# A change to a kernel

A Trainium2 kernel in Tile. Each change is traced through the code before it is run; then its result is given, and at the end why.

## The inputs

From the reference program:

~~~python
D_MODEL = 1024
BATCH = 1
SEQ = 256
DEPTH = 1
CHUNK = 64
CONV_DIM = D_MODEL
CONV_WIDTH = 31
GLA_HEADS = 4
GLA_DK = D_MODEL // 2
GLA_DV = D_MODEL
GLA_HK = GLA_DK // GLA_HEADS
GLA_HV = GLA_DV // GLA_HEADS
GATE_RANK = 16
GATE_TAU = 16.0
N_GROUPS = 8
EXPERTS_PER_GROUP = 8
N_EXPERTS = N_GROUPS * EXPERTS_PER_GROUP
TOP_K = 2
D_EXPERT = D_MODEL // 2
MOE_BLOCK = 128
LN_EPS = 1e-5
RMS_EPS = 1e-6
DEEPNORM_ALPHA = (2.0 * DEPTH) ** 0.25
DEEPNORM_BETA = (8.0 * DEPTH) ** -0.25
IN_SPLITS = (CONV_DIM, CONV_DIM, GLA_DK, GLA_DK, GLA_DV, GLA_DV, GATE_RANK, D_MODEL, D_MODEL)
D_IN_PROJ = sum(IN_SPLITS)
PLE_DIM = 256
EPS = 1e-6
LRU_WIDTH = 1024
LRU_BLOCKS = 8
LRU_BLOCK = LRU_WIDTH // LRU_BLOCKS
LRU_CONV = 4
LRU_C = 8.0
N_HEADS = 8
HEAD_DIM = 128
N_KV_HEADS = 2
GROUP = N_HEADS // N_KV_HEADS
ATTN_WIDTH = N_HEADS * HEAD_DIM
KV_WIDTH = N_KV_HEADS * HEAD_DIM
IDX_HEADS = 8
IDX_DIM = 64
TOPK_MAX = 256
Q_BLOCK = 128
N_BUCKETS = 32
MAX_DISTANCE = 128
D_FF = 3072
def setup_inputs(seed=0):
    out = dict(first_inputs(seed))
    for name, value in second_inputs(seed + 1).items():
        if name != "x":
            out[name + "_2"] = value
    return out
def setup_inputs(seed=0):
    import zlib
    import numpy as np
    out = dict(_drawn_inputs(seed))
    spreads = {}
    factors = {'b_in': 3.885,
     'conv_b': 3.681,
     'conv_ln_g': 2.86,
     'conv_ln_b': 5.34,
     'b_conv_out': 4.132,
     'b_gate_up': 3.554,
     'gla_norm_g': 3.708,
     'b_router_group': 6.873,
     'b_router_expert': 7.423,
     'lru_conv_b_2': 4.165,
     'lru_ba_2': 64.0,
     'lru_bx_2': 43.147,
     'q_norm_2': 8.0,
     'k_norm_2': 8.0,
     'ffn_conv_b_2': 8.0,
     'ple_norm_2': 7.568}
    for name, (base, spread) in spreads.items():
        noise = np.random.default_rng([zlib.crc32(name.encode()), seed]).standard_normal(out[name].shape)
        drawn = base * np.exp(spread * noise) if base else spread * noise
        out[name] = __import__('jax').numpy.asarray(drawn.astype(out[name].dtype))
    for name, factor in factors.items():
        out[name] = (out[name] * factor).astype(out[name].dtype)
    return out
~~~

## The kernel

This version passes the check below. Parts that the changes do not touch are left out, as marked.

~~~python
import math
from contextlib import ExitStack
import numpy as np
import concourse.bass as bass
import concourse.tile as tile
from concourse import mybir
F32 = mybir.dt.float32
F32R = mybir.dt.float32r
I32 = mybir.dt.int32
U32 = mybir.dt.uint32
AF = mybir.ActivationFunctionType
ALU = mybir.AluOpType
AX = mybir.AxisListType
PSUM = bass.MemoryType.PSUM
T = 256
D = 1024
P = 128
KC = D // P
NT = T // P
ALPHA = 2.0 ** 0.25
LN_EPS = 1e-5
RMS_EPS = 1e-6
CW = 31
N_EXP = 64
CAP = 32
N_BLK = 15
N_RING = (4, 9, 4)
def _wT(w):
    n = w.shape[1]
    return np.ascontiguousarray(w.reshape(8, P, n // 256, 256).transpose(2, 1, 0, 3)).reshape(-1, P, 2048)
def _wK(w):
    k, n = w.shape
    return np.ascontiguousarray(w.reshape(k // 512, 4, P, n // 512, 512).transpose(3, 0, 2, 1, 4)).reshape(-1, P, 2048)
def _pcol(v):
    v = np.asarray(v)
    lead = int(np.prod(v.shape[:-1])) if v.ndim > 1 else 1
    a = v.reshape(lead, -1, P)
    return a.transpose(2, 1, 0).reshape(P, -1)
VEC = {}
ROW = {}
CON = {}
def _pack(spec, parts):
    off = 0
    for name, n in parts:
        spec[name] = (off, n)
        off += n
    return off
NVEC = _pack(VEC, [
# ... lines 49 to 53 left out
NROW = _pack(ROW, [
    ("b_k", 512), ("b_v", 1024), ("b_out", 1024),
    ("ln1_g", 1024), ("ln1_b", 1024), ("ln2_g", 1024), ("ln2_b", 1024),
    ("mix_norm", 1024), ("ffn_norm", 1024), ("ple_norm", 1024),
])
NCON = _pack(CON, [("ident", 128), ("sl", 128), ("su", 128), ("cind", 2), ("iota", 64), ("causal", 128), ("buck", 384)])
# ... lines 60 to 66 left out
    def put(name, a):
        o, n = CON[name]
        c[:, o:o + n] = a
# ... lines 70 to 83 left out
def layout(inp):
# ... lines 85 to 90 left out
    def col(n):
        return w_in[:, OFF1[n][0]:OFF1[n][1]]
    def b1(n):
        return g["b_in"][0][OFF1[n][0]:OFF1[n][1]]
# ... lines 95 to 113 left out
    w2 = g["w_in_2"][0]
    lx, lg, qq, kk, vv, qi, ki, wi, ga, gb = np.split(w2, np.cumsum([1024, 1024, 1024, 256, 256, 512, 64, 8, 1024])[:9], axis=1)
    ga, lb = _wT(ga), _wT(g["w_lru_br_2"][0])
    parts = [_wT(lx), _wK(np.concatenate([kk, vv], 1)), _wT(qq), _wT(qi), _wT(lg),
             ga[0:2], lb[0:2], ga[2:4], lb[2:4], _wT(gb), _wT(g["w_attn_br_2"][0]), _wK(g["w_out_2"][0])]
    up = _wT(g["w_up_2"][0])
    for i in range(12):
# ... lines 121 to 141 left out
    out["vec"] = np.ascontiguousarray(np.concatenate([_pcol(vec[n]) for n in VEC], 1))
    row = {
        "b_k": b1("k"), "b_v": b1("v"), "b_out": g["b_out"][0],
        "ln1_g": g["ln1_g"][0], "ln1_b": g["ln1_b"][0],
        "ln2_g": g["ln2_g"][0], "ln2_b": g["ln2_b"][0],
        "mix_norm": g["mix_norm_2"][0], "ffn_norm": g["ffn_norm_2"][0], "ple_norm": g["ple_norm_2"][0],
    }
    out["row"] = np.ascontiguousarray(np.concatenate([row[n] for n in ROW])[None, :])
    out["con"] = consts()
    return out
class Builder:
    def __init__(self, tc, I, ctx, probe=None):
        self.tc, self.nc, self.I = tc, tc.nc, I
# ... lines 155 to 158 left out
        pool = lambda **k: ctx.enter_context(tc.tile_pool(**k))
        self.cpool = pool(name="cpool", bufs=1)
        self.ring = pool(name="ring", bufs=N_RING[0])
        self.small = pool(name="small", bufs=2)
        self.psum = pool(name="psum", bufs=8, space=PSUM)
        self.vec = self.cpool.tile([P, NVEC], F32, tag="vec", name="vec")
        self.con = self.cpool.tile([P, NCON], F32, tag="con", name="con")
        self.ones = self.cpool.tile([P, P], F32, tag="ones", name="ones")
        self.mhalf = self.cpool.tile([P, 8], F32, tag="mhalf", name="mhalf")
        self.x1 = self.cpool.tile([P, NT, D], F32, tag="x1", name="x1")
        self.acc = self.cpool.tile([P, NT, D], F32, tag="acc", name="acc")
        self.gain = self.cpool.tile([P, D], F32, tag="gain", name="gain")
        self.rb = self.cpool.tile([P, 8, T], F32, tag="rb", name="rb")
    def nm(self, s):
        self.n += 1
        return f"{s}_{self.n}"
    def t(self, pool, shape, tag, dt=F32, bufs=None):
        kw = {} if bufs is None else {"bufs": bufs}
        return pool.tile(shape, dt, tag=tag, name=self.nm(tag), **kw)
    def ps(self):
        return self.t(self.psum, [P, 512], "ps")
    def v(self, name, i=0, n=1):
        o, _ = VEC[name]
        return self.vec[:, o + i:o + i + n]
    def c(self, name):
        o, n = CON[name]
        return self.con[:, o:o + n]
    def row(self, pool, name, tag=None, n=None, bufs=None):
        o, w = ROW[name]
        t = self.t(pool, [P, w], tag or name, bufs=bufs)
        self.nc.sync.dma_start(t, self.I["row"][0:1, o:o + w].to_broadcast([P, w]))
        return t
    def spread_row(self, pool, name):
        nc = self.nc
        o, w = ROW[name]
        t = self.t(pool, [P, w], name)
        nc.scalar.dma_start(t[0:1, :], self.I["row"][0:1, o:o + w])
        for c in range(0, w, 512):
            ps = self.ps()
            nc.tensor.matmul(ps, self.ones[0:1, :], t[0:1, c:c + 512], start=True, stop=True)
            nc.scalar.copy(t[:, c:c + 512], ps)
        return t
    def load_gain(self, name):
        o, w = ROW[name]
        self.nc.sync.dma_start(self.gain, self.I["row"][0:1, o:o + w].to_broadcast([P, w]))
    def load(self, src, pool=None):
        w = self.t(pool or self.ring, [P, 2048], "w")
        self.nc.sync.dma_start(w, src)
        return w
    def next_w(self):
        self.wi += 1
        return self.load(self.W[self.wi - 1])
    def pump(self, n=None):
        if n is None:
            while self.fg or self.bg:
                (self.fg or self.bg).pop(0)()
            return
        if self.fg:
            self.fg.pop(0)()
        for _ in range(min(n, len(self.bg))):
            self.bg.pop(0)()
    def split(self, src, shape, pool, tag="hl"):
        nc = self.nc
        hi = self.t(pool, shape, tag + "h", F32R, bufs=3)
        lo = self.t(pool, shape, tag + "l", F32R, bufs=2)
        nc.scalar.copy(hi, src)
        nc.vector.tensor_tensor(lo, src, hi.bitcast(F32), ALU.subtract)
        self.pump(self.npump)
        return hi, lo
    def split_psum(self, hi, lo, ps):
        self.nc.scalar.copy(hi, ps)
        self.nc.vector.tensor_tensor(lo, ps, hi.bitcast(F32), ALU.subtract)
# ... lines 231 to 266 left out
    def rpow(self, out, src, scale, eps):
        n = out.shape[-1]
        t = self.t(self.small, [P, n], "rp")
        self.nc.vector.tensor_scalar(t, src, scale, eps, ALU.mult, ALU.add)
        self.nc.gpsimd.tensor_tensor(out, t, self.mhalf[:, :n], ALU.pow)
    def ln_stats(self, st, t, c, y):
        self.nc.vector.bn_stats(st[:, t, c, :], y)
    def layer_norm(self, st, t, y, out, g, b):
        nc = self.nc
        mv = self.t(self.small, [P, 2], "bmv")
        nc.vector.bn_aggr(mv, st[:, t].rearrange("p a b -> p (a b)"))
        rs = self.t(self.small, [P, 1], "brs")
        self.rpow(rs, mv[:, 1:2], 1.0, LN_EPS)
        for c in range(2):
            cs = slice(c * 512, (c + 1) * 512)
            nc.vector.scalar_tensor_tensor(out[:, cs], y[:, cs], mv[:, 0:1], g[:, cs], ALU.subtract, ALU.mult)
        for c in range(2):
            cs = slice(c * 512, (c + 1) * 512)
            nc.vector.scalar_tensor_tensor(out[:, cs], out[:, cs], rs, b[:, cs], ALU.mult, ALU.add)
    def setup(self):
        nc, I = self.nc, self.I
        cp = self.cpool
        self.wsm = self.t(cp, [P, KC, 88], "wsm")
        self.rel = self.t(cp, [32, 8], "rel")
        nc.scalar.dma_start(self.wsm, I["wsm"].rearrange("p (k c) -> p k c", k=KC))
        nc.scalar.dma_start(self.vec, I["vec"])
        nc.scalar.dma_start(self.con, I["con"])
        nc.scalar.dma_start(self.rel, I["rel"])
        nc.vector.memset(self.ones, 1.0)
        nc.vector.memset(self.mhalf, -0.5)
    def block1(self):
        nc, I, tc = self.nc, self.I, self.tc
        self.W, self.wi = I["w1"], 0
        ident = self.c("ident")
        with ExitStack() as es:
            self.hl = es.enter_context(tc.tile_pool(name="hl1", bufs=3, side="right"))
            late = es.enter_context(tc.tile_pool(name="late", bufs=2, side="right"))
            front = es.enter_context(ExitStack())
            s = front.enter_context(tc.tile_pool(name="s1", bufs=5))
            g4 = front.enter_context(tc.tile_pool(name="g4", bufs=1))
            def s8(shape, dt=F32):
                return self.t(s, shape, "s", dt)
            def q4(shape, dt=F32):
                return self.t(g4, shape, "q", dt, bufs=7)
            def e2(shape):
                return self.t(g4, shape, "e", bufs=2)
            self.nq = 7
            xt = self.t(self.ring, [P, 2048], "w")
            nc.sync.dma_start(xt, I["xT"])
            xtv = xt.rearrange("p (k t) -> p k t", k=KC)
# ... lines 317 to 337 left out
            def dec1():
                for t in range(NT):
                    ps = self.ps()
                    lps.append(ps)
                    nc.tensor.matmul(ps, fl[0:17, t * P:(t + 1) * P], gup[0:17, 0:512], start=True, stop=True)
                    nc.scalar.activation(ed[:, t, :], ps, AF.Abs)
                nc.scalar.activation(ed, ed, AF.Exp, scale=-1.0)
            def dec2():
                nc.scalar.activation(ed, ed, AF.Ln, bias=1.0)
                for t in range(NT):
                    nc.vector.scalar_tensor_tensor(la[:, t, :], lps[t], 0.0, ed[:, t, :], ALU.min, ALU.subtract)
                self.probe("la", la)
            def dec3():
                for t in range(NT):
                    ps = self.ps()
                    nc.tensor.matmul(ps, self.c("sl"), la[:, t, :], start=True, stop=True)
                    nc.scalar.activation(ed[:, t, :], ps, AF.Exp, scale=1.0 / 16.0)
            def dec4():
                ps = self.ps()
                psd = ps[:, 0:16].rearrange("p (h n) -> p h n", h=4)
                for h in range(4):
                    for t in range(NT):
                        nc.tensor.matmul(psd[:, h, 2 * t:2 * t + 2], la[:, t, h * P:(h + 1) * P], self.c("cind"), start=True, stop=True)
                nc.scalar.activation(dec, psd, AF.Exp, scale=1.0 / 16.0)
# ... lines 362 to 365 left out
            def conv(m):
                for j in reversed(range(CW)):
                    wj = self.vec[:, cw + m * CW + j:cw + m * CW + j + 1]
                    d = CW - 1 - j
                    a = acc[:, m, d:]
                    if d == 0:
                        self.bg.append(lambda a=a, wj=wj: nc.vector.tensor_scalar(
                            a, u[:, m, :], wj, self.v("conv_b", m), ALU.mult, ALU.add))
                    else:
                        self.bg.append(lambda a=a, wj=wj, d=d: nc.vector.scalar_tensor_tensor(
                            a, u[:, m, :T - d], wj, a, ALU.mult, ALU.add))
            pa = {}
            def ev_g(j, o):
                sg = e2([P, 2, T])
                for i in range(2):
                    m = 2 * j + i
                    nc.scalar.activation(sg[:, i, :], o[:, i, :], AF.Sigmoid, bias=self.v("b_g", m))
                    nc.vector.scalar_tensor_tensor(u[:, m, :], pa[j][:, i, :], self.v("b_a", m), sg[:, i, :], ALU.add, ALU.mult)
                    conv(m)
# ... lines 385 to 388 left out
            kt = q4([P, NT, 512])
            bk = self.row(g4, "b_k", "e", bufs=2)
            def ev_k(t, o):
                nc.vector.tensor_tensor(kt[:, t, :], o, bk, ALU.add)
                nc.vector.tensor_tensor(kt[:, t, :], kt[:, t, :], ed[:, t, :], ALU.mult)
            self.proj_tok(2, xh, xl, ev_k)
            qt = q4([P, 4, T])
            def ev_q(j, o):
                for i in range(2):
                    m = 2 * j + i
                    nc.scalar.activation(qt[:, m, :], o[:, i, :], AF.Identity, bias=bqs[:, m:m + 1], scale=128.0 ** -0.5)
            self.proj_T(2, xh, xl, ev_q)
            rT = s8([P, 8, T])
            def ev_r(j, o):
                for i in range(2):
                    m = 2 * j + i
                    nc.scalar.activation(rT[:, m, :], o[:, i, :], AF.Silu, bias=self.v("b_r", m))
                    nc.scalar.activation(rT[:, m, :], rT[:, m, :], AF.Copy, scale=self.v("gla_g", m))
            self.proj_T(4, xh, xl, ev_r)
            vt = self.x1
            bv = self.row(g4, "b_v", "q", bufs=7)
            for c in range(2):
                cs = slice(c * 512, (c + 1) * 512)
                self.proj_tok(2, xh, xl, lambda t, o: nc.vector.tensor_tensor(vt[:, t, cs], o, bv[:, cs], ALU.add))
            oh, ol = self.t(late, [P, 8, T], "m", F32R), self.t(late, [P, 8, T], "m", F32R)
            states, pso, rso = [], {}, {}
            def state(n):
# ... lines 416 to 447 left out
            def outT(t, hp):
                og = e2([P, 512])
                for i in range(2):
                    nc.scalar.activation(og[:, i * 256:(i + 1) * 256], pso[t, hp][:, i * 256:(i + 1) * 256], AF.Copy,
                                         scale=rso[t][:, 2 * hp + i:2 * hp + i + 1])
                ps = self.ps()
                for i in range(4):
                    nc.tensor.transpose(ps[:, i * P:(i + 1) * P], og[:, i * P:(i + 1) * P], ident)
                fs, ts = slice(4 * hp, 4 * hp + 4), slice(t * P, (t + 1) * P)
                y = e2([P, 4, P])
                nc.vector.tensor_tensor(y, ps.rearrange("p (i t) -> p i t", i=4), rT[:, fs, ts], ALU.mult)
                self.split_psum(oh[:, fs, ts], ol[:, fs, ts], y)
            self.fg += [lambda: state(0), lambda: state(1), lambda: outs(0), lambda: state(2), lambda: state(3), lambda: outs(1)]
            self.fg += [lambda t=t, hp=hp: outT(t, hp) for t in range(NT) for hp in range(2)]
            def gate(b0):
                sg = [q4([P, 4, T]) for _ in range(2)]
                def ev(j, o):
                    for k in range(2):
                        b = b0 + 2 * j + k
                        nc.scalar.activation(sg[j // 2][:, 2 * (j % 2) + k, :], o[:, k, :], AF.Tanh, bias=hb[:, b:b + 1], scale=0.5)
                self.proj_T(4, xh, xl, ev)
                return sg
# ... lines 470 to 473 left out
            self.pump()
            self.probe("conv", acc)
            zs = []
            self.conv_norm(acc, s8, g4, zs)
            m1 = s8([P, 8, T])
            self.proj_T(4, oh, ol, lambda j, o: nc.vector.scalar_tensor_tensor(
                m1[:, 2 * j:2 * j + 2, :], sgb[j // 2][:, 2 * (j % 2):2 * (j % 2) + 2, :], 1.0, o, ALU.add, ALU.mult))
            self.pump()
            zh, zl = zs
            mh, ml = self.t(late, [P, 8, T], "m", F32R), self.t(late, [P, 8, T], "m", F32R)
            def ev_c(j, o):
                sv = sga[j // 2][:, 2 * (j % 2):2 * (j % 2) + 2, :]
                js = slice(2 * j, 2 * j + 2)
                yc = e2([P, 2, T])
                for k in range(2):
                    nc.scalar.activation(yc[:, k, :], o[:, k, :], AF.Identity, bias=self.v("b_co", 2 * j + k))
                nc.vector.scalar_tensor_tensor(sv, sv, 1.0, yc, ALU.add, ALU.mult)
                nc.vector.tensor_tensor(m1[:, js, :], m1[:, js, :], sv, ALU.add)
                nc.scalar.copy(mh[:, js, :], m1[:, js, :])
                nc.vector.tensor_tensor(ml[:, js, :], m1[:, js, :], mh[:, js, :].bitcast(F32), ALU.subtract)
            self.proj_T(4, zh, zl, ev_c)
            self.probe("merged", m1)
            front.close()
            self.moe_ctx = ExitStack()
            self.ring2 = self.moe_ctx.enter_context(tc.tile_pool(name="ring2", bufs=N_RING[1]))
            self.load_gain("mix_norm")
            x1 = self.x1
            nc.sync.dma_start(x1, I["x"].rearrange("p (t d) -> p t d", t=NT))
            bo = self.row(late, "b_out", bufs=1)
            ln = self.rb.rearrange("p h (a b) -> p (h a) b", a=1).rearrange("p h b -> p (h b)")
            for i, n in enumerate(("ln1_g", "ln1_b")):
                o, w = ROW[n]
                nc.sync.dma_start(ln[:, i * D:(i + 1) * D], I["row"][0:1, o:o + w].to_broadcast([P, w]))
            for t in range(NT):
                nc.vector.scalar_tensor_tensor(x1[:, t, :], x1[:, t, :], ALPHA, bo, ALU.mult, ALU.add)
            st = self.t(self.small, [P, NT, 2, 6], "bst", bufs=1)
            def ev_o(c, t, o):
                xc = x1[:, t, c * 512:(c + 1) * 512]
                nc.vector.scalar_tensor_tensor(xc, o, 0.5, xc, ALU.mult, ALU.add)
                self.ln_stats(st, t, c, xc)
            for c in range(2):
                self.proj_tok(2, mh, ml, lambda t, o: ev_o(c, t, o))
            for t in range(NT):
                self.layer_norm(st, t, x1[:, t, :], x1[:, t, :], ln[:, 0:D], ln[:, D:2 * D])
            self.probe("x1", x1)
    def conv_norm(self, acc, s8, g4, zs):
        nc = self.nc
        bc = lambda v: v.rearrange("p (o t) -> p o t", o=1).to_broadcast([P, 4, T])
        mean, rstd = self.t(g4, [P, T], "mean"), self.t(g4, [P, T], "rstd")
        pv = []
        def n1():
            ps = self.ps()
            for m in range(8):
                nc.tensor.matmul(ps[:, :T], self.ones, acc[:, m, :], start=(m == 0), stop=(m == 7))
            nc.scalar.mul(mean, ps[:, :T], 1.0 / D)
            pv.append(self.ps())
        def n2(h):
            hs = slice(4 * h, 4 * h + 4)
            nc.vector.tensor_tensor(acc[:, hs, :], acc[:, hs, :], bc(mean), ALU.subtract)
            sq = self.t(g4, [P, 4, T], "q", bufs=self.nq)
            nc.scalar.activation(sq, acc[:, hs, :], AF.Square)
            for m in range(4):
                nc.tensor.matmul(pv[0][:, :T], self.ones, sq[:, m, :], start=(h == 0 and m == 0), stop=(h == 1 and m == 3))
        def n3():
            nc.vector.tensor_scalar(rstd, pv[0][:, :T], 1.0 / D, LN_EPS, ALU.mult, ALU.add)
            nc.scalar.activation(rstd, rstd, AF.Sqrt)
            nc.vector.reciprocal(rstd, rstd)
            zs.extend([s8([P, 8, T], F32R), s8([P, 8, T], F32R)])
        def n4(h):
            zh, zl = zs
            hs = slice(4 * h, 4 * h + 4)
            nc.vector.tensor_tensor(acc[:, hs, :], acc[:, hs, :], bc(rstd), ALU.mult)
            for m in range(4 * h, 4 * h + 4):
                nc.scalar.activation(acc[:, m, :], acc[:, m, :], AF.Silu, bias=self.v("cln_b", m), scale=self.v("cln_g", m))
            nc.scalar.copy(zh[:, hs, :], acc[:, hs, :])
            nc.vector.tensor_tensor(zl[:, hs, :], acc[:, hs, :], zh[:, hs, :].bitcast(F32), ALU.subtract)
        self.fg += [n1, lambda: n2(0), lambda: n2(1), n3, lambda: n4(0), lambda: n4(1)]
    def route(self, q):
        nc = self.nc
        ident = self.c("ident")
        x1T = self.acc.rearrange("p t (k c) -> p (t k) c", c=T)
        for t in range(NT):
            for b in range(2):
                ps = self.ps()
                for i in range(4):
                    f = 4 * b + i
                    nc.tensor.transpose(ps[:, i * P:(i + 1) * P], self.x1[:, t, f * P:(f + 1) * P], ident)
                eng = nc.vector.tensor_copy if t and b else nc.scalar.copy
                eng(x1T[:, 4 * b:4 * b + 4, t * P:(t + 1) * P], ps.rearrange("p (i t) -> p i t", i=4))
        ps = self.ps()
        for k in range(KC):
            nc.tensor.matmul(ps[:72, :T], self.wsm[:, k, 16:88], x1T[:, k, :], start=(k == 0), stop=(k == KC - 1))
        lgT = self.t(q, [72, T], "lgT")
        nc.scalar.activation(lgT, ps[:72, :T], AF.Identity, bias=self.v("b_rt")[0:72])
        ps = self.ps()
        for t in range(NT):
            nc.tensor.transpose(ps[:, t * 72:(t + 1) * 72], lgT[:, t * P:(t + 1) * P], ident[0:72, 0:72])
        lg = self.t(q, [P, NT, 72], "lg")
        nc.vector.tensor_copy(lg, ps[:, :NT * 72].rearrange("p (t c) -> p t c", t=NT))
        def sm(shape, tag):
            return self.t(q, shape, tag)
        B8 = [P, NT, 8]
        last = lambda a: a.rearrange("p (t o) -> p t o", o=1).to_broadcast(B8)
        io8 = self.c("iota")[:, 0:8].rearrange("p (o e) -> p o e", o=1).to_broadcast(B8)
        cand = sm(B8, "cand")
        im = sm([P, NT], "im")
        def first_max(src, tag):
            m, oh = sm([P, NT], tag + "m"), sm(B8, tag + "o")
            nc.vector.tensor_reduce(m, src, AX.X, ALU.max)
            nc.vector.tensor_tensor(cand, src, last(m), ALU.is_equal)
            nc.vector.scalar_tensor_tensor(cand, cand, -100.0, io8, ALU.mult, ALU.add)
            nc.vector.tensor_reduce(im, cand, AX.X, ALU.min)
            nc.vector.tensor_tensor(oh, cand, last(im), ALU.is_equal)
            return m, oh
        gl = lg[:, :, 0:8]
        gm, oh = first_max(gl, "g")
        tmp = sm([P, NT, 8, 8], "tmp")
        for t in range(NT):
            nc.vector.tensor_tensor(tmp[:, t], lg[:, t, 8:72].rearrange("p (g e) -> p e g", g=8),
                                    oh[:, t, :].rearrange("p (o g) -> p o g", o=1).to_broadcast([P, 8, 8]), ALU.mult)
        el = sm(B8, "el")
        nc.vector.tensor_reduce(el, tmp, AX.X, ALU.add)
        v1, e1 = first_max(el, "a")
        nc.vector.scalar_tensor_tensor(el, e1, -3.0e38, el, ALU.mult, ALU.add)
        v2, e2 = first_max(el, "b")
        ee = sm(B8, "ee")
        nc.vector.tensor_tensor(ee, e1, e2, ALU.add)
        ind = sm([P, NT, 64], "ind")
        def spread(out, e, t):
            nc.vector.tensor_tensor(out.rearrange("p (g e) -> p g e", g=8),
                                    oh[:, t, :].rearrange("p (g o) -> p g o", o=1).to_broadcast([P, 8, 8]),
                                    e[:, t, :].rearrange("p (o e) -> p o e", o=1).to_broadcast([P, 8, 8]), ALU.mult)
        for t in range(NT):
            spread(ind[:, t, :], ee, t)
        rk = self.rk
        ps = self.ps()
        nc.tensor.matmul(ps[:, 0:64], self.c("su"), ind[:, 0, :], start=True, stop=True)
        nc.tensor.matmul(ps[:, 64:128], self.c("su"), ind[:, 1, :], start=True, stop=False)
        nc.tensor.matmul(ps[:, 64:128], self.ones, ind[:, 0, :], start=False, stop=True)
        nc.vector.scalar_tensor_tensor(rk, ps[:, 0:128].rearrange("p (t e) -> p t e", t=NT), 1.0, ind, ALU.add, ALU.mult)
        nc.vector.tensor_scalar(rk, rk, -1.0, None, ALU.add)
        d, se, w1 = sm([P, NT], "d"), sm([P, NT], "se"), sm([P, NT], "w1")
        ex = sm(B8, "ex")
        nc.vector.tensor_tensor(ex, gl, last(gm), ALU.subtract)
        nc.scalar.activation(ex, ex, AF.Exp)
# ... lines 619 to 626 left out
        for t in range(NT):
            spread(self.wt[:, t, :], e1, t)
        ps = self.ps()
        nc.tensor.matmul(ps[:, :64], self.ones, ind[:, 0, :], start=True, stop=False)
        nc.tensor.matmul(ps[:, :64], self.ones, ind[:, 1, :], start=False, stop=True)
        cnt = sm([P, 64], "cnt")
        nc.vector.tensor_copy(cnt, ps[:, :64])
        self.probe("rk", rk)
        self.probe("wt", self.wt)
        return cnt
    def gather(self, G, xg, ne):
        nc = self.nc
        n = ne * CAP
        for k in range(KC):
            ps = self.ps()
            for t in range(NT):
                nc.tensor.matmul(ps[:, :n], self.x1[:, t, k * P:(k + 1) * P], G[:, t, :n], start=(t == 0), stop=(t == NT - 1))
            eng = nc.scalar.copy if k % 2 else nc.vector.tensor_copy
            eng(xg[:, k, :n], ps[:, :n])
    def expert(self, wts, xg, c0, ys, r0, q):
        nc = self.nc
        pa = self.ps()
        for k in range(KC):
            w = wts[k // 2][:, (k % 2) * 1024:(k % 2 + 1) * 1024]
            for j in range(4):
                nc.tensor.matmul(pa[j * 32:(j + 1) * 32, :256], xg[:, k, c0:c0 + CAP], w[:, j * 256:(j + 1) * 256],
                                 start=(k == 0), stop=(k == KC - 1), tile_position=(0, j * 32), skip_group_check=True)
        h = self.t(q, [64, 256], "h")
        nc.scalar.activation(h, pa[0:64, :256], AF.Silu)
        nc.vector.tensor_tensor(h, h, pa[64:128, :256], ALU.mult)
        pt = self.ps()
        for i in range(2):
            nc.tensor.transpose(pt[:, i * 64:(i + 1) * 64], h[:, i * P:(i + 1) * P], self.c("ident")[0:64, 0:64])
        hT = self.t(q, [P, 2, 2, CAP], "hT")
        nc.vector.tensor_copy(hT, pt[:, 0:128].rearrange("p (i a c) -> p i a c", i=2, a=2))
        py = self.ps()
        for k in range(4):
            w = wts[4 + k // 2][:, (k % 2) * 1024:(k % 2 + 1) * 1024]
            for j in range(4):
                nc.tensor.matmul(py[j * 32:(j + 1) * 32, :256], hT[:, k % 2, k // 2, :], w[:, j * 256:(j + 1) * 256],
                                 start=(k == 0), stop=(k == 3), tile_position=(0, j * 32), skip_group_check=True)
        for j in range(4):
            eng = nc.scalar.copy if j % 2 else nc.vector.tensor_copy
            eng(ys[r0:r0 + CAP, j * 256:(j + 1) * 256], py[j * 32:(j + 1) * 32, :256])
    def combine(self, WT, ys, rows=P, st=None):
        nc = self.nc
        for t in range(NT):
            for c in range(2):
                ps = self.ps()
                cs = slice(c * 512, (c + 1) * 512)
                nc.tensor.matmul(ps, WT[:rows, t * P:(t + 1) * P], ys[:rows, cs], start=True, stop=True)
                nc.vector.tensor_tensor(self.acc[:, t, cs], self.acc[:, t, cs], ps, ALU.add)
                if st is not None:
                    self.ln_stats(st, t, c, self.acc[:, t, cs])
    def moe(self):
        nc, tc = self.nc, self.tc
        wm = self.I["wm"]
        with ExitStack() as es:
            es.enter_context(self.moe_ctx)
            pool = lambda **k: es.enter_context(tc.tile_pool(side="right", **k))
            q = pool(name="mq", bufs=2)
            s = pool(name="ms", bufs=1)
            self.rk = self.t(s, [P, NT, 64], "rk", bufs=1)
            self.wt = self.t(s, [P, NT, 64], "wt", bufs=1)
            r3 = es.enter_context(ExitStack())
            ring3 = r3.enter_context(tc.tile_pool(name="ring3", bufs=N_RING[2], side="right"))
            with tc.tile_pool(name="mr", bufs=1, side="right") as mr:
                cnt = self.route(mr)
                rk, wt = self.rk, self.wt
                for t in range(NT):
                    nc.scalar.mul(self.acc[:, t, :], self.x1[:, t, :], ALPHA)
                tabs = self.moe_rest_tables(cnt, s)
            iota = self.c("iota")
            turn = [self.ring] * N_RING[0] + [self.ring2] * N_RING[1] + [ring3] * N_RING[2]
            def load(src, i):
                return self.load(src, turn[i % len(turn)])
            lg, lb = self.spread_row(s, "ln2_g"), self.spread_row(s, "ln2_b")
            nl = 0
            for g in range(16):
                gs = slice(g * 4, (g + 1) * 4)
                G = self.t(s, [P, NT, 4 * CAP], "G")
                W = self.t(s, [P, NT, 4 * CAP], "W")
                for t in range(NT):
                    Gv = G[:, t].rearrange("p (e c) -> p e c", c=CAP)
                    nc.vector.tensor_tensor(
                        Gv, iota[:, 0:CAP].rearrange("p (o c) -> p o c", o=1).to_broadcast([P, 4, CAP]),
                        rk[:, t, gs].rearrange("p (e o) -> p e o", o=1).to_broadcast([P, 4, CAP]), ALU.is_equal)
                    nc.vector.tensor_tensor(
                        W[:, t].rearrange("p (e c) -> p e c", c=CAP), Gv,
                        wt[:, t, gs].rearrange("p (e o) -> p e o", o=1).to_broadcast([P, 4, CAP]), ALU.mult)
                xg = self.t(s, [P, KC, 4 * CAP], "xg")
                self.gather(G, xg, 4)
                ps = self.ps()
                for t in range(NT):
                    nc.tensor.transpose(ps[:, t * P:(t + 1) * P], W[:, t, :], self.c("ident"))
                WT = self.t(s, [P, T], "WT")
                nc.scalar.copy(WT, ps[:, :T])
                ys = self.t(s, [P, D], "ys")
                for i in range(4):
                    e = 4 * g + i
                    wts = [load(wm[e, j], nl + j) for j in range(6)]
                    nl += 6
                    self.expert(wts, xg, i * CAP, ys, i * CAP, q)
                    if 5 * e < T:
                        self.early_bias(5 * e, min(5, T - 5 * e), self.rel)
                if g == 15:
                    self.moe_rest(tabs, rk, wt, s, q, load)
                    st = self.t(self.small, [P, NT, 2, 6], "bst", bufs=1)
                    self.combine(WT, ys, st=st)
                else:
                    self.combine(WT, ys)
            self.probe("ffn", self.acc)
            ss = self.t(self.small, [P, NT, 2], "rss")
            for t in range(NT):
                self.layer_norm(st, t, self.acc[:, t, :], self.x1[:, t, :], lg, lb)
                for c in range(2):
                    self.sq_half(ss, t, c)
            self.probe("x2", self.x1)
            r3.close()
            return ss
    def moe_rest_tables(self, cnt, s):
        nc = self.nc
        f = lambda tag: self.t(s, [P, 64], tag, bufs=1)
        nb, st, en, tmp = f("nb"), f("nbs"), f("nbe"), f("nbt")
        nc.vector.tensor_scalar(nb, cnt, float(CAP), None, ALU.is_gt)
        for m in range(2, T // CAP):
            nc.vector.tensor_scalar(tmp, cnt, float(CAP * m), None, ALU.is_gt)
            nc.vector.tensor_tensor(nb, nb, tmp, ALU.add)
        nc.vector.tensor_tensor_scan(en, self.ones[:, 0:64], nb, 0.0, ALU.mult, ALU.add)
        nc.vector.tensor_tensor(st, en, nb, ALU.subtract)
        tot = self.t(s, [P, 1], "ntot", I32, bufs=1)
        nc.vector.tensor_copy(tot, en[:, 63:64])
        jc = self.t(s, [P, 1], "jc", bufs=1)
        nc.vector.memset(jc, 0.0)
        return st, en, tot, jc
    def moe_rest(self, tabs, rk, wt, s, q, load):
        nc, tc = self.nc, self.tc
        st, en, tot, jc = tabs
        iota = self.c("iota")
        total = nc.values_load(tot[0:1, 0:1], min_val=0, max_val=N_BLK)
        with tc.For_i(0, total, 1):
            S = self.t(s, [P, 64], "rS", bufs=1)
            a = self.t(s, [P, 64], "ra", bufs=1)
            nc.vector.tensor_scalar(S, st, jc, None, ALU.is_le)
            nc.vector.tensor_scalar(a, en, jc, None, ALU.is_gt)
            nc.vector.tensor_tensor(S, S, a, ALU.mult)
            ef = self.t(s, [P, 2], "ref", bufs=1)
            ei = self.t(s, [P, 1], "rei", I32, bufs=1)
            nc.vector.tensor_tensor(a, S, iota, ALU.mult)
            nc.vector.tensor_reduce(ef[:, 0:1], a, AX.X, ALU.add)
            nc.vector.tensor_copy(ei, ef[:, 0:1])
            nc.vector.tensor_scalar(a, st, jc, -1.0, ALU.subtract, ALU.mult)
            nc.vector.scalar_tensor_tensor(a, a, 1.0, S, ALU.add, ALU.mult)
            nc.vector.tensor_reduce(ef[:, 1:2], a, AX.X, ALU.add)
            nc.vector.tensor_scalar(ef[:, 1:2], ef[:, 1:2], float(CAP), None, ALU.mult)
            G = self.t(s, [P, NT, CAP], "rG", bufs=1)
            Wr = self.t(s, [P, NT, CAP], "rW", bufs=1)
            rw = self.t(s, [P, NT, 2], "rrw", bufs=1)
            for t in range(NT):
                for i, src in enumerate((rk, wt)):
                    nc.vector.tensor_tensor(a, S, src[:, t, :], ALU.mult)
                    nc.vector.tensor_reduce(rw[:, t, i:i + 1], a, AX.X, ALU.add)
                nc.vector.tensor_tensor(rw[:, t, 0:1], rw[:, t, 0:1], ef[:, 1:2], ALU.subtract)
                nc.vector.tensor_scalar(G[:, t, :], iota[:, 0:CAP], rw[:, t, 0:1], None, ALU.is_equal)
                nc.vector.tensor_scalar(Wr[:, t, :], G[:, t, :], rw[:, t, 1:2], None, ALU.mult)
            nc.vector.tensor_scalar(jc, jc, 1.0, None, ALU.add)
            e = nc.sync.value_load(ei[0:1, 0:1], min_val=0, max_val=N_EXP - 1)
            wts = [load(self.I["wm"][bass.ds(e, 1), j].rearrange("o p c -> (o p) c"), j) for j in range(6)]
            xg = self.t(s, [P, KC, 4 * CAP], "xg")
            self.gather(G, xg, 1)
            ps = self.ps()
            for t in range(NT):
                nc.tensor.transpose(ps[0:CAP, t * P:(t + 1) * P], Wr[:, t, :], self.c("ident"))
            WT = self.t(s, [P, T], "rWT", bufs=1)
            nc.vector.tensor_copy(WT[0:CAP, :], ps[0:CAP, :T])
            ys = self.t(self.ring2, [P, 2048], "w")[:, 0:D]
            self.expert(wts, xg, 0, ys, 0, q)
            self.combine(WT, ys, CAP)
    def early_bias(self, j0, n, rel):
        nc = self.nc
        o, _ = CON["buck"]
        ps = self.ps()
        for i in range(n):
            j = j0 + i
            x = 127 - j if j < 128 else 127 + 128 - (j - 128)
            nc.tensor.matmul(ps[:, i * 8:(i + 1) * 8], self.con[0:32, o + x:o + x + P], rel, start=True, stop=True)
        nc.vector.tensor_copy(self.rb[:, :, j0:j0 + n], ps[:, :n * 8].rearrange("p (j h) -> p h j", h=8))
    def sq_half(self, ss, t, c):
        j = self.ps()
        self.nc.scalar.activation(j, self.x1[:, t, c * 512:(c + 1) * 512], AF.Square, scale=D ** -0.5, accum_out=ss[:, t, c:c + 1])
    def rms_T(self, ss, s8, q):
        nc = self.nc
# ... lines 819 to 824 left out
        for t in range(NT):
            xs = self.t(q, [P, D], "q", bufs=self.nq)
            for b in range(2):
                bs = slice(b * 512, (b + 1) * 512)
                nc.vector.scalar_tensor_tensor(xs[:, bs], self.x1[:, t, bs], rs[:, t:t + 1], self.gain[:, bs], ALU.mult, ALU.mult)
                ps = self.ps()
                for i in range(4):
# ... lines 832 to 853 left out
    def ple(self, c):
        nc = self.nc
        w = self.t(self.ring, [P, 2048], "w")
        nc.sync.dma_start(w[:, 0:1536], self.I["wpp"][c])
        pss = []
        for t in range(NT):
            pss.append(self.ps())
            for k in range(2):
                nc.tensor.matmul(pss[t], w[:, D + k * T + t * P:D + k * T + (t + 1) * P], w[:, k * 512:(k + 1) * 512],
                                 start=(k == 0), stop=(k == 1))
        return pss
    def block2(self, out, ss):
        nc, I, tc = self.nc, self.I, self.tc
        self.W, self.wi = I["w2"], 0
        x = self.x1
        ident = self.c("ident")
        def q4(shape, dt=F32):
            return self.t(qp, shape, "q", dt)
        with ExitStack() as es:
            self.hl = es.enter_context(tc.tile_pool(name="hl2", bufs=3))
            s = es.enter_context(tc.tile_pool(name="s2", bufs=6))
            inner = es.enter_context(ExitStack())
            qp = inner.enter_context(tc.tile_pool(name="q2", bufs=7))
            self.nq = 7
            def s8(shape, dt=F32):
                return self.t(s, shape, "s", dt)
            c8 = self.t(self.small, [P, 8], "c8", bufs=1)
            self.softplus_neg(c8, self.v("lam", 0, 8))
# ... lines 882 to 885 left out
            xh, xl = self.rms_T(ss, s8, qp)
            self.load_gain("ffn_norm")
            at = inner.enter_context(tc.tile_pool(name="at", bufs=1))
            bg = self.bg.append
# ... lines 890 to 893 left out
            def gates(m):
                ua, r, ii = lr[m // 4]
                i = m % 4
                ps = self.ps()
                nc.tensor.matmul(ps[:, 0:T], wab[:, m, :], ua[:, i, :], start=True, stop=True)
                nc.tensor.matmul(ps[:, T:2 * T], wab[:, 8 + m, :], ua[:, i, :], start=True, stop=True)
                nc.scalar.activation(r[:, i, :], ps[:, 0:T], AF.Sigmoid, bias=self.v("ba", m))
                nc.scalar.activation(ii[:, i, :], ps[:, T:2 * T], AF.Sigmoid, bias=self.v("bx", m))
            def tanhs(g):
                ua, r, ii = lr[g]
                nc.vector.tensor_tensor(ii, ii, ua, ALU.mult)
                for i in range(4):
                    nc.scalar.activation(ua[:, i, :], r[:, i, :], AF.Tanh, scale=c8[:, 4 * g + i:4 * g + i + 1])
            def exps(g):
                ua, r, ii = lr[g]
                for i in range(4):
                    nc.scalar.activation(r[:, i, :], r[:, i, :], AF.Exp, scale=nc8[:, 4 * g + i:4 * g + i + 1])
            def mults(g):
                th, a, ii = lr[g]
                mu = q4([P, 4, T])
                nc.vector.tensor_tensor(mu, a, a, ALU.mult)
                nc.vector.scalar_tensor_tensor(th, mu, 1.0, th, ALU.add, ALU.mult)
                nc.scalar.activation(th, th, AF.Sqrt)
                nc.vector.tensor_tensor(ii, th, ii, ALU.mult)
                for i in range(4):
                    nc.vector.tensor_tensor_scan(th[:, i, :], a[:, i, :], ii[:, i, :], 0.0, ALU.mult, ALU.add)
# ... lines 920 to 922 left out
                def ev_x(j, o):
                    for i in range(2):
                        m = 2 * j + i
                        a = ua[:, m % 4, :]
                        for k in (3, 2, 1, 0):
                            wk = self.vec[:, cw + 4 * m + k:cw + 4 * m + k + 1]
                            d = 3 - k
                            if d == 0:
                                nc.scalar.activation(a, o[:, i, :], AF.Identity, bias=self.v("lconv_b", m), scale=wk)
                            else:
                                nc.vector.scalar_tensor_tensor(a[:, d:], o[:, i, :T - d], wk, a[:, d:], ALU.mult, ALU.add)
# ... lines 934 to 945 left out
            def knorm():
                for t in range(NT):
                    ss = self.t(self.small, [P, 2], "kss")
                    rs = self.t(self.small, [P, 2], "krs")
                    for h in range(2):
                        e = self.t(at, [P, P], "ke")
                        nc.scalar.activation(e, kv[:, t, h * P:(h + 1) * P], AF.Square, accum_out=ss[:, h:h + 1])
                    self.rpow(rs, ss, 1.0 / P, RMS_EPS)
                    for h in range(2):
                        nc.vector.tensor_scalar(kv[:, t, h * P:(h + 1) * P], kv[:, t, h * P:(h + 1) * P], rs[:, h:h + 1], None, ALU.mult)
            def ktrans():
                psk = self.ps()
                for t in range(NT):
                    for h in range(2):
                        nc.tensor.transpose(psk[:, h * T + t * P:h * T + (t + 1) * P], kv[:, t, h * P:(h + 1) * P], ident)
                nc.scalar.mul(kT, psk.rearrange("p (h t) -> p h t", h=2), gk)
# ... lines 962 to 964 left out
            def ev_q(j, o):
                nc.vector.tensor_copy(qT[:, 2 * j:2 * j + 2, :], o)
                e = self.t(at, [P, 2, T], "qs", bufs=2)
                nc.scalar.activation(e, o, AF.Square)
                def sums():
                    for m in range(2):
                        for t in range(NT):
                            nc.tensor.matmul(pss[t][:, 2 * j + m:2 * j + m + 1], e[:, m, t * P:(t + 1) * P], self.ones[:, 0:1], start=True, stop=True)
                self.fg += [lambda: None, sums]
            self.proj_T(4, xh, xl, ev_q)
            rq = self.t(at, [P, NT, 8], "rq")
            def qnorm():
                for t in range(NT):
                    self.rpow(rq[:, t, :], pss[t][:, 0:8], 1.0 / P, RMS_EPS)
                nc.vector.tensor_scalar(rq, rq, 128.0 ** -0.5, None, ALU.mult)
# ... lines 980 to 1022 left out
            def top8(t, i):
                n, sc = (t + 1) * P, neg[t]
                m8 = self.t(self.small, [P, 8], "m8")
                nc.vector.max(m8, sc[:, :n])
                nc.vector.match_replace(sc[:, :n], m8, sc[:, :n], -3.4e38)
                if i == 7:
                    cd = sc[:, t * P:n]
                    nc.vector.tensor_scalar(sc[:, :n], sc[:, :n], -3.4e38, None, ALU.is_equal)
                    nc.vector.tensor_tensor(cd, cd, cz, ALU.mult)
                    nc.vector.tensor_scalar(sc[:, :n], sc[:, :n], 1.0, 1.0e30, ALU.subtract, ALU.mult)
# ... lines 1033 to 1036 left out
            def soft(t, h):
# ... lines 1038 to 1040 left out
                L = self.t(at, [P, T], "L", bufs=5)
# ... lines 1042 to 1054 left out
            def probT(t, h):
                L = Ls.pop((t, h))
                pt = self.ps()
                for b in range(t + 1):
                    nc.tensor.transpose(pt[:, b * P:(b + 1) * P], L[:, b * P:(b + 1) * P], ident)
                if t == 0:
                    nc.scalar.copy(PT0[:, h, :], pt[:, :P])
                else:
                    nc.scalar.copy(PT1[:, :, h, :], pt[:, :2 * P].rearrange("p (b t) -> p b t", b=2))
            LAG = 3
# ... lines 1065 to 1078 left out
            def ev_l(j, o):
                i = slice(2 * (j % 2), 2 * (j % 2) + 2)
                js = slice(2 * j, 2 * j + 2)
                gl = self.t(at, [P, 2, T], "qs", bufs=2)
                nc.scalar.activation(gl, o, AF.Gelu_apprx_tanh)
                nc.vector.tensor_tensor(gl, gl, lr[j // 2][0][:, i, :], ALU.mult)
                nc.scalar.copy(yh[:, js, :], gl)
                nc.vector.tensor_tensor(yl[:, js, :], gl, yh[:, js, :].bitcast(F32), ALU.subtract)
# ... lines 1087 to 1113 left out
            def ev_b(j, o):
                m = slice(2 * j, 2 * j + 2)
                sv = sgb[j // 2][:, 2 * (j % 2):2 * (j % 2) + 2, :]
                nc.vector.scalar_tensor_tensor(sv, sv, 1.0, o, ALU.add, ALU.mult)
                nc.vector.tensor_tensor(m1[:, m, :], m1[:, m, :], sv, ALU.add)
                nc.scalar.copy(mh[:, m, :], m1[:, m, :])
                nc.vector.tensor_tensor(ml[:, m, :], m1[:, m, :], mh[:, m, :].bitcast(F32), ALU.subtract)
# ... lines 1121 to 1123 left out
            def ev_o(c, t, o, f):
                xc = x[:, t, c * 512:(c + 1) * 512]
                nc.vector.scalar_tensor_tensor(xc, o, f, xc, ALU.mult, ALU.add)
                self.sq_half(ss, t, c)
# ... lines 1128 to 1131 left out
            qp = es.enter_context(tc.tile_pool(name="q3", bufs=4))
            sf = es.enter_context(tc.tile_pool(name="sf", bufs=2))
            self.nq = 4
            pp = self.acc
            def ple_norm(c):
                pss = self.ple(c)
                r = self.rms_T(ss, s8, qp)
                for t in range(NT):
                    nc.scalar.copy(pp[:, t, c * 512:(c + 1) * 512], pss[t])
                return r
# ... lines 1142 to 1151 left out
                def ev_fg(j, o):
                    for i in range(2):
                        m = 2 * j + i
                        a = gt[:, i, :]
                        for k in (2, 1, 0):
                            wk = self.vec[:, fw + 3 * m + k:fw + 3 * m + k + 1]
                            d = 2 - k
                            if d == 0:
                                nc.scalar.activation(a, o[:, i, :], AF.Identity, bias=self.v("fconv_b", m), scale=wk)
                            else:
                                nc.vector.scalar_tensor_tensor(a[:, d:], o[:, i, :T - d], wk, a[:, d:], ALU.mult, ALU.add)
                    nc.scalar.activation(gt, gt, AF.Gelu_apprx_tanh)
                def ev_fu(j, o):
                    js = slice(2 * (j % 4), 2 * (j % 4) + 2)
                    nc.vector.tensor_tensor(gt, gt, o, ALU.mult)
                    h, l = hh[j // 4][:, js, :], hl[j // 4][:, js, :]
                    nc.scalar.copy(h, gt)
                    nc.vector.tensor_tensor(l, gt, h.bitcast(F32), ALU.subtract)
# ... lines 1170 to 1172 left out
                def __init__(self, ts):
                    self.ts = ts
                def __getitem__(self, i):
                    return self.ts[i[1] // 8][:, i[1] % 8, i[2]]
# ... lines 1177 to 1183 left out
                def ev_p(t, o):
                    e = self.t(qp, [P, 512], "q", bufs=4)
                    nc.scalar.activation(e, o, AF.Sigmoid)
                    nc.vector.tensor_tensor(e, e, pp[:, t, cs], ALU.mult)
                    nc.vector.tensor_tensor(e, e, x[:, t, cs], ALU.add)
                    nc.sync.dma_start(out[t * P:(t + 1) * P, cs], e)
                self.proj_tok(2, xh, xl, ev_p)
def kernel(**inputs):
# ... lines 1192 to 1195 left out
    arrays, I = {}, {}
    for name, a in lay.items():
        arrays[f"in_{name}_dram"] = a
        I[name] = nc.dram_tensor(f"in_{name}_dram", a.shape, mybir.dt.from_np(a.dtype), kind="ExternalInput").ap()
    out = nc.dram_tensor("out_0_dram", (1, T, D), F32, kind="ExternalOutput").ap()
# ... lines 1201 to 1209 left out
~~~

## The check

Each version is built for the chip and then run in the instruction-level simulator with its race detector on. The run must end, and the outputs must be finite and agree with the reference within bounds. A version can fail by a data race, a semaphore race, a deadlock, NaN or inf, wrong values, a read of memory that it has not written, or a refusal by the build. The simulator fills memory that was never written with NaN and refuses most reads of bytes that still belong to an earlier tile. Tile gives a tile its slot at its first write; tiles of one tag take their slots in the order in which the code first writes them, while other ready work may be reordered; a deadlock over slots is found when the kernel is built. The race detector takes semaphore waits and drains, with what follows from them, as order. Queue order serves between TensorE's matmuls and transposes, except in the row-tile case below; on another engine it does not order a compute instruction's write after an earlier compute instruction's read, whatever the distance. It also counts as data races, when nothing orders them, two engines on one PSUM bank and 32-partition quadrant, reads included; two matmuls from different row tiles of one tiling mode into one bank and quadrant; and two Pool instructions in which different Q7 cores both read or both write the same 16 partitions, the cores being counted from each operand's start partition. A wait on an engine's compute instruction covers its earlier compute instructions. Most reads of SBUF or PSUM bytes last written under another tensor's name are refused, padding included.

## Change 1, to the kernel above

~~~diff
--- before.py
+++ after.py
@@ -24,7 +24,7 @@
 N_EXP = 64
 CAP = 32
 N_BLK = 15
-N_RING = (4, 9, 4)
+N_RING = (4, 10, 5)
 def _wT(w):
     n = w.shape[1]
     return np.ascontiguousarray(w.reshape(8, P, n // 256, 256).transpose(2, 1, 0, 3)).reshape(-1, P, 2048)
@@ -188,16 +188,14 @@
         t = self.t(pool, [P, w], tag or name, bufs=bufs)
         self.nc.sync.dma_start(t, self.I["row"][0:1, o:o + w].to_broadcast([P, w]))
         return t
-    def spread_row(self, pool, name):
+    def spread_row(self, t, name):
         nc = self.nc
         o, w = ROW[name]
-        t = self.t(pool, [P, w], name)
         nc.scalar.dma_start(t[0:1, :], self.I["row"][0:1, o:o + w])
         for c in range(0, w, 512):
             ps = self.ps()
             nc.tensor.matmul(ps, self.ones[0:1, :], t[0:1, c:c + 512], start=True, stop=True)
             nc.scalar.copy(t[:, c:c + 512], ps)
-        return t
     def load_gain(self, name):
         o, w = ROW[name]
         self.nc.sync.dma_start(self.gain, self.I["row"][0:1, o:o + w].to_broadcast([P, w]))
@@ -496,16 +494,16 @@
             front.close()
             self.moe_ctx = ExitStack()
             self.ring2 = self.moe_ctx.enter_context(tc.tile_pool(name="ring2", bufs=N_RING[1]))
-            self.load_gain("mix_norm")
             x1 = self.x1
             nc.sync.dma_start(x1, I["x"].rearrange("p (t d) -> p t d", t=NT))
-            bo = self.row(late, "b_out", bufs=1)
+            self.load_gain("b_out")
             ln = self.rb.rearrange("p h (a b) -> p (h a) b", a=1).rearrange("p h b -> p (h b)")
             for i, n in enumerate(("ln1_g", "ln1_b")):
                 o, w = ROW[n]
                 nc.sync.dma_start(ln[:, i * D:(i + 1) * D], I["row"][0:1, o:o + w].to_broadcast([P, w]))
             for t in range(NT):
-                nc.vector.scalar_tensor_tensor(x1[:, t, :], x1[:, t, :], ALPHA, bo, ALU.mult, ALU.add)
+                nc.vector.scalar_tensor_tensor(x1[:, t, :], x1[:, t, :], ALPHA, self.gain, ALU.mult, ALU.add)
+            self.load_gain("mix_norm")
             st = self.t(self.small, [P, NT, 2, 6], "bst", bufs=1)
             def ev_o(c, t, o):
                 xc = x1[:, t, c * 512:(c + 1) * 512]
@@ -551,6 +549,14 @@
     def route(self, q):
         nc = self.nc
         ident = self.c("ident")
+        room = [0]
+        def sm(shape, tag):
+            n = int(np.prod(shape[1:]))
+            room[0] += n
+            a = q[:, room[0] - n:room[0]]
+            for i, d in enumerate(shape[:1:-1]):
+                a = a.rearrange("p (x y) -> p x y", y=d) if i == 0 else a.rearrange("p (x z) y -> p x z y", z=d)
+            return a
         x1T = self.acc.rearrange("p t (k c) -> p (t k) c", c=T)
         for t in range(NT):
             for b in range(2):
@@ -563,15 +569,13 @@
         ps = self.ps()
         for k in range(KC):
             nc.tensor.matmul(ps[:72, :T], self.wsm[:, k, 16:88], x1T[:, k, :], start=(k == 0), stop=(k == KC - 1))
-        lgT = self.t(q, [72, T], "lgT")
+        lgT = sm([P, T], "lgT")[0:72, :]
         nc.scalar.activation(lgT, ps[:72, :T], AF.Identity, bias=self.v("b_rt")[0:72])
         ps = self.ps()
         for t in range(NT):
             nc.tensor.transpose(ps[:, t * 72:(t + 1) * 72], lgT[:, t * P:(t + 1) * P], ident[0:72, 0:72])
-        lg = self.t(q, [P, NT, 72], "lg")
+        lg = sm([P, NT, 72], "lg")
         nc.vector.tensor_copy(lg, ps[:, :NT * 72].rearrange("p (t c) -> p t c", t=NT))
-        def sm(shape, tag):
-            return self.t(q, shape, tag)
         B8 = [P, NT, 8]
         last = lambda a: a.rearrange("p (t o) -> p t o", o=1).to_broadcast(B8)
         io8 = self.c("iota")[:, 0:8].rearrange("p (o e) -> p o e", o=1).to_broadcast(B8)
@@ -690,17 +694,15 @@
             self.wt = self.t(s, [P, NT, 64], "wt", bufs=1)
             r3 = es.enter_context(ExitStack())
             ring3 = r3.enter_context(tc.tile_pool(name="ring3", bufs=N_RING[2], side="right"))
-            with tc.tile_pool(name="mr", bufs=1, side="right") as mr:
-                cnt = self.route(mr)
-                rk, wt = self.rk, self.wt
-                for t in range(NT):
-                    nc.scalar.mul(self.acc[:, t, :], self.x1[:, t, :], ALPHA)
-                tabs = self.moe_rest_tables(cnt, s)
+            cnt = self.route(self.t(s, [P, D], "ys"))
+            rk, wt = self.rk, self.wt
+            for t in range(NT):
+                nc.scalar.mul(self.acc[:, t, :], self.x1[:, t, :], ALPHA)
+            tabs = self.moe_rest_tables(cnt, s)
             iota = self.c("iota")
             turn = [self.ring] * N_RING[0] + [self.ring2] * N_RING[1] + [ring3] * N_RING[2]
             def load(src, i):
                 return self.load(src, turn[i % len(turn)])
-            lg, lb = self.spread_row(s, "ln2_g"), self.spread_row(s, "ln2_b")
             nl = 0
             for g in range(16):
                 gs = slice(g * 4, (g + 1) * 4)
@@ -730,6 +732,10 @@
                     if 5 * e < T:
                         self.early_bias(5 * e, min(5, T - 5 * e), self.rel)
                 if g == 15:
+                    lgb = self.t(self.ring, [P, 2048], "w")
+                    lg, lb = lgb[:, 0:D], lgb[:, D:]
+                    self.spread_row(lg, "ln2_g")
+                    self.spread_row(lb, "ln2_b")
                     self.moe_rest(tabs, rk, wt, s, q, load)
                     st = self.t(self.small, [P, NT, 2, 6], "bst", bufs=1)
                     self.combine(WT, ys, st=st)
@@ -797,9 +803,9 @@
             ps = self.ps()
             for t in range(NT):
                 nc.tensor.transpose(ps[0:CAP, t * P:(t + 1) * P], Wr[:, t, :], self.c("ident"))
-            WT = self.t(s, [P, T], "rWT", bufs=1)
+            tail = self.t(self.ring2, [P, 2048], "w")
+            ys, WT = tail[:, 0:D], tail[:, D:D + T]
             nc.vector.tensor_copy(WT[0:CAP, :], ps[0:CAP, :T])
-            ys = self.t(self.ring2, [P, 2048], "w")[:, 0:D]
             self.expert(wts, xg, 0, ys, 0, q)
             self.combine(WT, ys, CAP)
     def early_bias(self, j0, n, rel):
~~~

### Trace

**Step 1. Hunks in order.**
- `N_RING = (4, 10, 5)`: ring2 and ring3 each gain one 8192-byte slot per partition, and `turn` has 19 entries.
- `spread_row(self, t, name)` fills a tile view given by the caller.
- The tail of block1: `b_out` goes through `self.gain` instead of a `late` tile, and `mix_norm` is loaded afterwards.
- `route`: a new `sm` cuts views from one tile `q`. `lgT`, `lg`, `cand`, `tmp`, `ind`, `cnt` and the rest become column ranges.
- `moe`: pool `mr` is gone, the scratch is a tile of tag "ys" in `ms`, and the early `spread_row` calls are removed.
- At `g == 15`, `lgb` takes a slot of `self.ring` for both ln2 rows.
- `moe_rest`: `ys` and `WT` share one ring2 tile `tail`.

**Step 2. The view builder.** `shape[:1:-1]` takes the dims from the last down to index 2. For `[P, 2, 72]` it is `[72]`, so `"p (x y) -> p x y", y=72` gives [P,2,72]. For `[P, 2, 8, 8]` it is `[8, 8]`: first [P,16,8], then `"p (x z) y -> p x z y", z=8` gives [P,2,8,8] in row-major order. For `[P, NT]` and `[P, 64]` the list is empty and the flat slice is returned. All shapes are right.

**Step 3. Does the scratch overrun 1024 columns?** lgT 256; lg 144 makes 400; cand 16, im 2: 418; first_max "g" 18: 436; tmp 128: 564; el 16: 580; "a" and "b" 36: 616; ee 16: 632; ind 128: 760; d, se, w1 6: 766; ex 16: 782; cnt 64: 846. Lines 619 to 626 are left out; 178 columns remain for them. On the printed lines no view leaves the tile.

**Step 4. Does any view get read before it is written?** `lgT` is rows 0 to 71, written by the activation and read by two transposes. `lg` is copied whole. `cand`, `im`, `m`, `oh` are written within `first_max` before use; `tmp[:, t]` is written for both t before the reduce. `spread` fills all 64 columns of `ind[:, t, :]`. `cnt` is copied from `ps[:, :64]`. Ranges are disjoint and all lie in one tile, so no foreign name enters. Operands start at partition 0, so no two-input VectorE instruction mixes start quadrants.

**Step 5. The scratch and group 0's `ys`.** Tag "ys" has one slot. The scratch's last reads are `moe_rest_tables(cnt, s)` on VectorE. Group 0's `ys` first write is expert 0's evacuation, which waits for that release. The tables need nothing from group 0, so there is no cycle. Experts 0 to 3 write rows 0, 32, 64, 96 for 32 rows over 4×256 columns, so `combine` reads only bytes written under the new tile.

**Step 6. `self.gain`.** `load_gain("b_out")` precedes the two `scalar_tensor_tensor` reads. `load_gain("mix_norm")` rewrites gain afterwards, and Tile tracks that write-after-read. The DMA sits on sync and may hold later weight loads there, but the two VectorE reads depend only on the x and b_out DMAs issued earlier on sync. The printed first need of mix_norm is `rms_T` in block2. Closed.

**Step 7. The 19-slot rotation.** Expert 0 uses indices 0 to 5: four ring, two ring2. Expert 31 starts at 186 % 19 = 15, so ring3 four times, then ring twice. Expert 63 starts at 378 % 19 = 17: two ring3, then all four ring slots with j = 2..5. `lgb` then needs a ring slot. Expert 63's j = 2 is released after its k = 4, 5 matmuls, and nothing in expert 63 needs `lgb`. It is placed.

**Step 8. Can the loop deadlock with lgb held?** `lgb` is read by `layer_norm` after the loop, so it keeps a ring slot. In the loop `load(..., j)` for j = 0..3 goes to ring, four tiles over three free slots. j = 3 must await wts[0], whose last reads are the k = 0 and k = 1 matmuls of `expert`. Those need wts[0] and `xg` from `gather`; neither depends on wts[3]. If j = 4, 5 stand behind j = 3 on sync, they feed only the second product. `tail`, third in ring2 after them, is first written by the WT copy. The k = 0, 1 matmuls do not read it, and the j = 3 load waits on them alone. Slots come from the free pool, so the held slot need not be the one awaited. Each iteration repeats this with releases inside the body. No cycle.

**Step 9. `tail`.** `ys = tail[:, 0:D]` and `WT = tail[:, D:D + T]` fill columns 0 to 1279 of 2048. WT rows 0 to 31 come from VectorE, and ys rows 0 to 31 from `expert`. `combine(WT, ys, CAP)` reads just rows :32 of each. Nothing unwritten is read.

**Step 10. The ln2 rows.** For `lg` the scalar DMA writes row 0 of columns 0 to 1023, the matmul reads `t[0:1, c:c + 512]`, and the copy overwrites all 128 rows of those columns after the matmul. `lb` does the same at column 1024. `layer_norm` slices both within 1024 columns. No later ring load can take the slot before those reads.

**Step 11. Space in the expert phase.** The Trainium skill gives about 208 KiB per partition. cpool without vec: con 3848, ones 512, mhalf 32, x1 8192, acc 8192, gain 4096, rb 8192, wsm 2816, rel 32: 35912. ring, ring2 and ring3 are 19×8192 = 155648. ms: rk, wt 1024; G, W 2048; xg 4096; WT 1024; ys 4096; tables 1024 + 64; loop tiles about 1120: 14496. mq: 2×(1024 + 512) = 3072. The sum is 209128, leaving about 3,700 for vec and small. NVEC's list is left out; names in use suggest about 500 columns, near 2000 bytes, and the small tags in sight are under 1 KiB. It fits narrowly, but cannot be totalled. The net growth is about 3.7 KiB: +16384, less 8192 for lg and lb, 1024 for rWT, and mr's roughly 3.4 KiB.

**Step 12. Space at the block1 tail.** ring2 overlaps `late` and `hl1`. Growth is 8192 less the removed 4096 of b_out. With cpool 35912, ring 32768, ring2 81920, late "m" 16384 and, if `split` works on [P, 2048], hl1 40960, the total is 207944, leaving about 5 KiB for vec and small.

**Step 13. Forecast.** No printed line gives a fault. The riskiest new access is the held `lgb` slot against four ring loads in the loop, closed by wts[0] being finished at k = 1 in `expert`. The residual risk is the narrow space sum with unseen small tiles and NVEC. A pass is expected.

Verdict before the run: it passes the check (chance of passing: 81 in 100).

### Result

The version deadlocked.

~~~text
DeadlockException: Deadlock detected!
Tile w_1328_8893 (needed by I-8840, BassTileLoopBlock from kernel.py::773) is waiting for a slot of tag 'w' of pool 'ring' (bufs=4); only 1 of that tag's slots is held (by w_1316_8811), but this control-flow block can't start until as many are free as its body uses.
If the tiles on a line above must be live at the same time, raise bufs= for their tag or give some of them another tag.
  line 1207, in kernel: with tile.TileContext(nc) as tc, ExitStack() as ctx:
~~~

## Trying a fix

The message names pool 'ring', bufs=4: the loop block cannot start until as many slots are free as its body uses, and 1 is held. In `moe_rest` the loads use `turn[j % len(turn)]`, so j = 0 to 3 ask `self.ring` for four slots. The change's line `lgb = self.t(self.ring, [P, 2048], "w")` holds one, because `layer_norm` reads it after the loop. At most three can be free. The releases inside the body, on which step 8 relies, come too late for the block's start. A repair must keep all four ring slots free at entry. `self.ring2` has 10 slots and its body use is three: j = 4, 5 and `tail`. It stays open past `layer_norm`, so it can hold `lgb` without new space. ring3 would also serve, but it closes sooner.

~~~diff
--- before.py
+++ after.py
@@ -733,5 +733,5 @@
                         self.early_bias(5 * e, min(5, T - 5 * e), self.rel)
                 if g == 15:
-                    lgb = self.t(self.ring, [P, 2048], "w")
+                    lgb = self.t(self.ring2, [P, 2048], "w")
                     lg, lb = lgb[:, 0:D], lgb[:, D:]
                     self.spread_row(lg, "ln2_g")
~~~

With `lgb` in ring2, the four ring slots are free once expert 63 has finished, and nine of ring2's 10 slots can serve the three tiles of the body. Expert 63 starts at index 17 of 19 and so takes none of ring2. `lgb` is written before the loop and read before `moe` closes ring2. Pool sizes do not change. What remains is a hidden fault, such as the space for block1's tail or an unseen read of the scratch views. Chance of passing: 88 in 100.

The patched version passed the check.

The run confirms that the loop can start with `lgb` in `ring2`, and the pass extends to the simulator only, since the patched version was not run on a chip. The patch cures the fault for the check. It gives up one `ring2` slot during the loop and no part of the change. "must keep all four ring slots free at entry" is too strong: loading with `j + 4` would ask `ring` for none, and `ring2` for seven of 10, `tail` included; no run tried it.

## Why change 1 failed

The deciding rule comes from the message: the slots of a tag for the tiles that a control-flow block's body uses, at most `bufs`, are counted for the whole block, and those that these tiles do not already hold must be free before it starts. The loop thus waits for a slot that is freed only by code behind it.

The kernel before the change had the same four loads, but held `lg` and `lb` in pool `ms`, so all four ring slots could come free.

On a chip. The build stops while the instructions are being ordered, so no program exists and nothing reaches a chip.

The trace in hindsight. Step 8 went wrong. It had the right place and the right count, "four tiles over three free slots", and then argued that j = 3 "must await wts[0]", ending with "No cycle". That assumed, without checking, that a loop body takes slots one at a time, like straight-line code, so that a slot released inside the body can make up for one missing at its start. The order of releases inside `expert` does not matter here.

Step 13 repeated the error by calling that access closed. Step 7's placement of `lgb` itself stands, and neither step 11 nor step 12 bears on this failure.

To carry over. When a tile that is written before a `For_i` and read only after it moves into a pool that the loop body also uses, count the slots of that tag that the body uses in that pool (its tiles, but at most `bufs`: this loop's 16 `ps` tiles over 8 slots pass), add the tiles held across the loop that the body does not use, and compare the sum with `bufs`; by this message, as many slots as the body uses must be free before it starts, and a release inside it comes too late.
